# A change to a kernel

A Trainium2 kernel in raw Bass. Each change is traced through the code before it is run; then its result is given, and at the end why.

## The inputs

From the reference program:

~~~python
D_MODEL = 1024
BATCH = 1
SEQ = 512
DEPTH = 2
N_MIXERS = 2
N_NSA_LAYERS = (DEPTH + N_MIXERS - 1) // N_MIXERS
N_SSD_LAYERS = DEPTH // N_MIXERS
NSA_HEADS = 16
NSA_HEAD_DIM = 64
NSA_KV_GROUPS = 4
NSA_HEADS_PER_GROUP = NSA_HEADS // NSA_KV_GROUPS
COMP_BLOCK = 32
COMP_STRIDE = 16
COMP_HIDDEN = 256
SEL_BLOCK = 64
N_SELECT = 16
N_LOCAL_BLOCKS = 2
WINDOW = 512
N_BRANCHES = 3
WIN_Q_BLOCK = 128
SEL_Q_BLOCK = 16
NSA_Q_DIM = NSA_HEADS * NSA_HEAD_DIM
NSA_KV_DIM = NSA_KV_GROUPS * NSA_HEAD_DIM
NSA_PROJ_DIM = NSA_Q_DIM + 2 * N_BRANCHES * NSA_KV_DIM + NSA_HEADS * N_BRANCHES
SSD_EXPAND = 2
SSD_D_INNER = SSD_EXPAND * D_MODEL
SSD_HEAD_DIM = 64
SSD_HEADS = SSD_D_INNER // SSD_HEAD_DIM
SSD_GROUPS = 4
SSD_STATE = 128
SSD_CONV = 4
SSD_CHUNK = 128
SSD_CONV_DIM = SSD_D_INNER + 2 * SSD_GROUPS * SSD_STATE
SSD_PROJ_DIM = SSD_D_INNER + SSD_CONV_DIM + SSD_HEADS
FFN_HIDDEN = 2816
FFN_CONV = 3
RMS_EPS = 1e-6
NEG_INF = -1e30
SEL_FORCE = 1e9
DEPTH_2 = 1
CHUNK = 64
def setup_inputs(seed=0):
    out = dict(first_inputs(seed))
    for name, value in second_inputs(seed + 1).items():
        if name != "x":
            out[name + "_2"] = value
    return out
def setup_inputs(seed=0):
    import zlib
    import numpy as np
    out = dict(_drawn_inputs(seed))
    spreads = {}
    factors = {'ssd_conv_b': 3.601, 'ssd_d': 3.685, 'ada_b_2': 3.679, 'norm_gains_2': 8.0}
    for name, (base, spread) in spreads.items():
        noise = np.random.default_rng([zlib.crc32(name.encode()), seed]).standard_normal(out[name].shape)
        drawn = base * np.exp(spread * noise) if base else spread * noise
        out[name] = __import__('jax').numpy.asarray(drawn.astype(out[name].dtype))
    for name, factor in factors.items():
        out[name] = (out[name] * factor).astype(out[name].dtype)
    return out
~~~

## The kernel

This version passes the check below. Parts that the changes do not touch are left out, as marked.

~~~python
from contextlib import ExitStack
import numpy as np
import concourse.bass as bass
from concourse import mybir
F32 = mybir.dt.float32
F32R = mybir.dt.float32r
ALU = mybir.AluOpType
ACT = mybir.ActivationFunctionType
AX = mybir.AxisListType
P = 128
S = 512
NT = S // P
D = 1024
KD = D // P
# ... lines 15 to 17 left out
HD = 64
NQ = 8
NC = (S - 32) // 16 + 1
SH = 32
CH = 24
DT_AT = CH
NZ = 16
# ... lines 25 to 37 left out
SLOTS = 4
RAWS = 3
# ... lines 40 to 47 left out
START, TILES, PARTS, FIRST = {}, {}, {}, {}
PANELS, PLACE, AT = [], [], {}
def order_of(name, n, parts, lead):
    held = HELD if name in SEAMS else 0
# ... lines 52 to 57 stand in the diff
    START[_name], TILES[_name], PARTS[_name], FIRST[_name] = len(PANELS), _n, _parts, _lead
    for _t, _p in order_of(_name, _n, _parts, _lead):
        AT[_name, _t, _p] = len(PANELS)
        PLACE.append((_t, _p))
# ... lines 62 to 74 stand in the diff
    return len(PARTS[name]) - 1
def held_panel(name, t):
    return AT[name, t, last_part(name)]
# ... lines 78 to 85 left out
for _name, _k in OPERANDS:
    XT[_name] = _n
    _n += _k
EV, MV = {}, {}
_n = 0
for _name, _k in [("NSA_IN", 17), ("UP1", 44), ("SSD_IN", 41), ("UP2", 44), ("CONV_IN", 24), ("UP3", 44)]:
    EV[_name] = _n
    _n += _k
MV = {_name: 8 * _n for _n, _name in enumerate(SEAMS)}
HV = {_name: HELD * _n for _n, _name in enumerate(SEAMS)}
RES = {_name: 16 * _n for _n, _name in enumerate(SEAMS)}
# ... lines 97 to 121 left out
COL = {}
_n = 0
for _name, _k in PARAMS:
    COL[_name] = _n
# ... lines 126 to 137 left out
USERS, TURN_AT, PACK_AT, SCORE_AT = [], {}, {}, {}
# ... lines 139 to 153 left out
V_FIRST, GATES, K_FIRST, Q_FIRST = 4, 8, 9, 11
# ... lines 155 to 159 left out
def taken(c):
    return c + 1 if c < V_FIRST else c - 3
Q_PANEL = (11, 12, 13, 14, 17, 18, 19, 20)
K_PANEL = {9: (0, 0), 10: (1, 0), 15: (0, 1), 16: (1, 1)}
class Chain:
    def __init__(self, eng, sem):
        self.eng, self.sem, self.n, self.off = eng, sem, 0, 0
# ... lines 167 to 170 left out
    def wait(self, value=None):
        self.eng.wait_ge(self.sem, self.n + self.off if value is None else value)
def build(nc, w8, w22, xT, params, heads, w_cmp, w_ada, out):
    with ExitStack() as ctx:
        def sem(name):
            return ctx.enter_context(nc.semaphore(name))
        base = [16512]
        def sb(name, shape, dt=F32, at=None):
            size = 4 * int(np.prod(shape[1:]))
            size = (size + 31) // 32 * 32
            if at is None:
                at = base[0]
                base[0] += size
            assert at + size <= 229344, (name, at + size)
            t = nc.alloc_sbuf_tensor_at(name, shape, dt, offset=at)
            where[name] = at
            return t
        where = {}
        h = sb("h", [P, KD, S])
        raw = [sb(f"raw{k}", [P, D]) for k in range(RAWS)]
        whi = [sb(f"whi{k}", [P, D], F32R) for k in range(SLOTS)]
        wlo = [sb(f"wlo{k}", [P, D], F32R) for k in range(SLOTS)]
        rstd_b = sb("rstd_b", [P, S])
        ssum = sb("ssum", [P, S])
        sqr = sb("sqr", [P, 2, S])
        tmp = sb("tmp", [P, 2, S])
# ... lines 197 to 203 stand in the diff
        gmod = sb("gmod", [P, 4, KD])
        root, rt, eps = small[:, 4:8], small[:, 8:12], small[:, 26:27]
        arena = (base[0] + 511) // 512 * 512
        def at(kb):
            return arena + int(kb * 1024)
# ... lines 209 to 220 left out
        WIN = 32
# ... lines 222 to 236 left out
        gtok = sb("gtok", [P, NT, 48], F32, at(125.5))
        stat = sb("stat", [P, 4, 32], F32, at(126.25))
        kct = sb("kct", [P, 2, NC], F32, at(126.75))
        cstat = sb("cstat", [P, 2, 32], F32, at(127))
        cbias = sb("cbias", [P, 4], F32, at(127.25))
# ... lines 242 to 248 stand in the diff
        ada_w = sb("ada_w", [P, ADA_RING, ADA_SLICE], F32, at(22))
        cv = sb("cv", [P, CH, S], F32, at(32))
# ... lines 251 to 260 left out
        rowb = [sb("row0", [P, S], F32, at(112)), sb("row1", [P, S], F32, at(114)),
                sb("row2", [P, S], F32, at(116)), sb("row3", [P, S], F32, where["ssum"])]
        xbuf = [sb("xbuf0", [P, S], F32, at(118.25)), sb("xbuf1", [P, S], F32, at(120.25)),
                sb("xbuf2", [P, S], F32, at(124.25)), sb("xbuf3", [P, S], F32, at(127.25))]
        cum_t = sb("cum_t", [SH, NT, P], F32, at(127.25))
# ... lines 266 to 276 stand in the diff
        yc_lo = sb("yc_lo", [P, KD, S], F32R, at(80))
        m_conv = sb("m_conv", [P, KD, S], F32, at(96))
        cpad = sb("cpad", [P, UP], F32, at(112))
        cyt = sb("cyt", [P, 2, S], F32, at(115))
        cum_rows = nc.dram_tensor("cum_rows", (NT, SH, P), F32, kind="Internal").ap()
        exp_rows = nc.dram_tensor("exp_rows", (NT, SH, P), F32, kind="Internal").ap()
        bank = [ctx.enter_context(nc.psum_tensor(f"bank{k}", [P, 512], F32)) for k in range(8)]
        stat_ps, bc_ps = bank[5], bank[4]
        s_raw = [sem(f"raw_landed{k}") for k in range(RAWS)]
# ... lines 286 to 290 left out
        s_in = sem("inputs_landed")
        s_const = sem("constants_made")
        s_hi = sem("weight_hi_made")
        s_lo = sem("weight_lo_made")
        s_pe = sem("panels_multiplied")
        s_ev = sem("in_tiles_taken")
# ... lines 297 to 317 left out
        s_tap = sem("first_taps_made")
        s_cg = sem("gates_convolved")
# ... lines 320 to 326 stand in the diff
        s_dup = [sem(f"shifted_{n}_landed") for n in "kv"]
        s_cm = sem("compress_matmuls")
# ... lines 329 to 352 left out
        s_mod = sem("modulation_kept")
        s_cacc = sem("conv_sums_made")
# ... lines 355 to 361 stand in the diff
        s_bt = sem("b_kept")
        s_ac = sem("cumsums_made")
# ... lines 364 to 418 left out
        def gates_of(t):
            at_ = 24 * (t // 4) + 3 * (t % 4)
# ... lines 421 to 423 left out
        def in_bank(c):
            return bank[IN_RING[c % 6]]
# ... lines 426 to 438 left out
        def _(sp):
            sp.dma_start(par[:, 0:64], params[:, 0:64]).then_inc(s_gain, 16)
            def load(g):
                src, at_, off, nb = PANELS[g]
# ... lines 443 to 449 stand in the diff
                    sp.wait_ge(s_ada_w[n % ADA_RING], 16 * (n // ADA_RING))
                    sp.wait_ge(s_ada_k, n - ADA_RING + 1)
                sp.dma_start(ada_w[:, n % ADA_RING, :], w_ada[n // KD, n % KD])\
                    .then_inc(s_ada_w[n % ADA_RING], 16)
            def load_tokens(j):
                sp.dma_start(h[:, j, :], xT[:, j, :]).then_inc(s_x[j], 16)
            def store_rows(rows, tile, made, n):
                sp.wait_ge(made, 1)
                sp.dma_start(rows.rearrange("c h t -> h c t"), tile[:, :, :]).then_inc(s_stored, 16)
                sp.wait_ge(s_stored, 16 * n)
# ... lines 460 to 469 left out
            def scan_rows(first, last):
                for U in range(first, last):
                    if U < 8 * NT:
                        spread_row(U)
                    if U == 10:
                        sp.wait_ge(s_cv, 40)
                    if U >= 10:
                        spread_exp_row(U - 2)
            sp.dma_start(raw[0][:, 0:D // 2], w8[0][:, 0:D // 2]).then_inc(s_first, 16)
            load_tokens(1)
            sp.dma_start(raw[0][:, D // 2:D], w8[0][:, D // 2:D]).then_inc(s_raw[0], 16)
            for j in (3, 5, 7):
                load_tokens(j)
            for g, j in ((1, 3), (2, 5)):
                sp.wait_ge(s_x[j], 16)
# ... lines 485 to 495 stand in the diff
                if g == scan_at + 4:
                    store_rows(exp_rows, exp_t, s_erows, 2)
# ... lines 498 to 500 left out
                for half, name in enumerate(("DOWN1", "DOWN2")):
                    k = g - START[name] - 7
                    if 0 <= k < 16:
                        sp.wait_ge(s_pe, START[name])
                        for n in (2 * k, 2 * k + 1):
                            load_ada(KD * ADA_HALF * half + n)
            at_ = RES["DOWN3"]
# ... lines 508 to 584 left out
        def _(pe):
# ... lines 586 to 625 left out
            def product(bk, g, kb, k, last, hi, lo, tok=slice(0, S), split=False):
                w = g % SLOTS
                cols = slice(kb * P, (kb + 1) * P)
                pe.matmul(bk[:, tok], whi[w][:, cols], hi[:, k, tok], start=k == 0, stop=False,
                          skip_group_check=split)
                pe.matmul(bk[:, tok], whi[w][:, cols], lo[:, k, tok], start=False, stop=False,
# ... lines 632 to 637 stand in the diff
                    if t >= 6:
                        pe.wait_ge(s_ev, EV[name] + t - 6 + 1)
# ... lines 640 to 661 left out
                for t in range(first, TILES[name]):
                    for (tile, _), extra in between:
# ... lines 664 to 669 stand in the diff
                        if q is not None and t == first + 1 and kb == KD - 1:
                            spread(q, None)
                        mm = product(in_bank(t), panel(name, t), kb, kb, kb == KD - 1, xhi, xlo)
                    mm.then_inc(s_pe, 1)
            def project_out(name, hi, lo, q, freed, skip=0, only=None, ada=None, between=(), in_tail=()):
# ... lines 675 to 768 left out
            def whole(c, b, halfway=None):
                pe.wait_ge(s_lo, c + 1)
                for kb in range(KD):
                    if halfway is not None and kb == KD // 2:
                        halfway(Q_NSA_PRE, None)
                    mm = product(psum_ap(b), c, kb, kb, kb == KD - 1, xhi, xlo)
                mm.then_inc(s_pe, 1)
            whole(3, 3, spread)
            pe.wait_ge(s_rb, 1)
            for c in range(V_FIRST, V_FIRST + 4):
                pe.wait_ge(s_lo, c + 1)
                w = c % SLOTS
                for kk in range(2):
                    k = 2 * (c - V_FIRST) + kk
                    cols = slice(kk * S, (kk + 1) * S)
                    for t in range(NT):
                        tk = slice(t * P, (t + 1) * P)
                        bk = bank[4 + t][:, :]
# ... lines 787 to 790 left out
            def compress_in(kv):
                pe.wait_ge(s_w1, 16 * (kv + 1))
                pe.wait_ge(s_dup[kv], 64)
                pe.wait_ge(s_ev, kv + 1)
                w1, dup = (w1_k, dk) if kv == 0 else (w1_v, dv)
                for hh in range(2):
                    for m in range(16):
                        at_ = (m % 8) * (WIN + 2) + m // 8
                        mm = pe.matmul(bank[kv][:, hh * 132:(hh + 1) * 132], w1[:, m, hh * P:(hh + 1) * P],
                                       dup[:, :, at_:at_ + WIN + 1], start=m == 0, stop=m == 15)
                mm.then_inc(s_cm, 1)
            w2 = [par[:, COL["w2"] + kv * P:COL["w2"] + (kv + 1) * P].rearrange("p (a d) -> p a d", a=2)
# ... lines 803 to 809 stand in the diff
            pe.wait_ge(s_gelu, 2)
# ... lines 811 to 816 left out
            pe.wait_ge(s_ev, taken(GATES))
            whole(K_FIRST + 1, 2)
            pe.wait_ge(s_gelu, 4)
            for g in range(4):
                for hh in range(2):
                    mm = pe.matmul(bank[5][:, g * HD:(g + 1) * HD],
# ... lines 823 to 831 stand in the diff
            whole(Q_FIRST + 1, 7)
            def scores(s):
                (t, qt), j = step_of(s), s // 16
                n = (qt + 1) * P
                if s % 4 == 0:
                    pe.wait_ge(s_ev, taken(Q_PANEL[t]))
                for r in range(2):
                    for a in range(2):
                        rows, g = slice(a * HD, (a + 1) * HD), 2 * r + a
# ... lines 841 to 844 left out
            def compressed_scores(t):
# ... lines 846 to 848 left out
                for qt in range(NT):
                    for a in range(2):
                        rows = slice(a * HD, (a + 1) * HD)
# ... lines 852 to 854 left out
            def turn(s, unit):
                qt, n = step_of(s)[1], TURN_AT[s] + unit
                turn_bank_free(pe, n)
                for k, g in enumerate(turned_units(s)[unit]):
                    pe.wait_ge(s_P, 4 * s + g + 1)
                    for kb in range(qt + 1):
                        at_ = (k * (qt + 1) + kb) * P
# ... lines 862 to 923 left out
            def tail_norm(q, name):
# ... lines 925 to 936 stand in the diff
                for c in range(NT):
                    mm = pe.matmul(bank[5][0:SH, c * P:(c + 1) * P], dtk[:, c, 1, :], usum[:, :],
# ... lines 939 to 1019 left out
            def scan_ahead():
                pe.wait_ge(s_cv, 24)
                pe.wait_ge(s_ev, EV["SSD_IN"] + 39)
                turn_b(0)
                turn_x(0)
# ... lines 1025 to 1031 stand in the diff
                c, g = G // 4, G % 4
                if G >= 2:
# ... lines 1034 to 1037 left out
                if G == 0:
                    pe.wait_ge(s_ev, EV["UP2"])
# ... lines 1040 to 1053 left out
            project_out("SSD_OUT", yhi, ylo, Q_SSD_POST, scan_left,
                        between=[(3, step(spread_ready, 2)), (4, last_sums), (6, step(spread_ready, 3))])
# ... lines 1056 to 1077 left out
        def _(act):
            chain = Chain(act, s_act)
            def weight_hi(g):
# ... lines 1081 to 1086 stand in the diff
                act.activation(whi[g % SLOTS][:, 0:n], raw[g % RAWS][:, 0:n], ACT.Copy).then_inc(s_hi, 1)
            def stats_root(q, half=None):
                act.wait_ge(s_stat, NORM[q, half])
                act.activation(root[:, few(half)], stat_bank(q, half)[:, few(half)], ACT.Sqrt, scale=1.0 / D,
                               bias=eps).then_inc(s_sqrt, 1)
            def stats_keep(q):
                act.wait_ge(s_bc, NORM[q, None])
                act.activation(rstd_b[:, :], bc_ps[:, :], ACT.Copy).then_inc(s_rb, 1)
# ... lines 1095 to 1186 left out
            act.activation(whi[0][:, 0:half], raw[0][:, 0:half], ACT.Copy).then_inc(s_first_hi, 1)
            act.wait_ge(s_gain, 16)
            for j in range(KD):
                act.wait_ge(s_x[j], 16)
                act.activation(xhi[:, j, :], h[:, j, :], ACT.Copy, scale=col("gains", j)).then_inc(s_xh, 1)
                if j == 1:
                    act.wait_ge(s_raw[0], 16)
                    act.activation(whi[0][:, half:D], raw[0][:, half:D], ACT.Copy).then_inc(s_hi, 1)
            for g in range(1, 4):
                weight_hi(g)
# ... lines 1197 to 1203 stand in the diff
            act.wait_ge(s_w1, 16)
            act.dma_start(w1_v[:, :, :], w_cmp[1]).then_inc(s_w1, 16)
            act.wait_ge(s_const, 1)
            stats_root(Q_NSA_PRE)
            weight_hi(4)
# ... lines 1209 to 1211 left out
            for kv, dup in enumerate((dk, dv)):
                act.wait_ge(s_pos, 2 * kv + 2)
# ... lines 1214 to 1220 left out
            def gelu(kv):
                act.wait_ge(s_cbias, kv + 1)
                for hh in range(2):
                    src = bank[kv][:, hh * 132:(hh + 1) * 132].rearrange("p (g c) -> p g c", c=33)[:, :, 0:32]
                    if kv:
                        dst, src = hv[:, hh, :, :, :], src.unsqueeze(2).to_broadcast([P, 4, NT, 32])
                    else:
                        dst = hg[:, hh, :, :]
                    act.activation(dst, src, ACT.Gelu_apprx_tanh,
                                   bias=cbias[:, 2 * kv + hh:2 * kv + hh + 1]).then_inc(s_gelu, 1)
            gelu(0)
# ... lines 1232 to 1240 stand in the diff
                act.wait_ge(s_nb, 1 + s)
                for g in heads_:
                    act.activation(pbuf[:, s % 3, g, 0:n], pbuf[:, s % 3, g, 0:n], ACT.Exp, scale=QSCALE,
                                   bias=stat[:, b, 4 + g:5 + g], accum_out=stat[:, b, 8 + g:9 + g])\
                        .then_inc(s_e, 1)
            def compressed_exps(t):
                act.wait_ge(s_cd, t + 1)
                p = pcmp[:, t % 2, :, :, 0:NC].rearrange("p a q c -> p (a q) c")
                act.activation(p, p, ACT.Exp, scale=QSCALE).then_inc(s_ce, 1)
            def keep_turned(s):
# ... lines 1251 to 1253 left out
                for u, gs in enumerate(turned_units(s)):
                    at_ = TURN_AT[s] + u
# ... lines 1256 to 1259 left out
                if s % 4 == 0:
                    t, at_ = s // 4, PACK_AT[s // 4]
# ... lines 1262 to 1291 left out
            def ssd_tap(c):
# ... lines 1293 to 1295 left out
                act.activation(cacc[:, c % 2, :], spad[:, 3:3 + S], ACT.Identity,
                               scale=col("ssd_w", 4 * c + 3), bias=col("ssd_b", c)).then_inc(s_tap, 1)
            def ssd_silu(c):
                if c > DT_AT:
                    act.wait_ge(s_ev, EV["SSD_IN"] + c + 1)
                    dst = zb[:, c - DT_AT - 1, :]
                else:
                    act.wait_ge(s_cacc, c + 1)
                    dst = cv[:, c, :]
                act.activation(dst, cacc[:, c % 2, :], ACT.Silu).then_inc(s_cv, 1)
# ... lines 1306 to 1318 stand in the diff
                    act.wait_ge(s_stored, 32)
                elif G == 2:
                    act.wait_ge(s_pe, START["SSD_OUT"])
# ... lines 1322 to 1355 left out
            for c in range(1, 41):
                if c == 2:
                    weight_hi(st + c + 1 + SLOTS)
                if 3 < c < 39:
                    weight_hi(st + c + SLOTS)
                if c < DT_AT:
                    ssd_tap(c)
                    ssd_silu(c - 1)
                elif c == DT_AT:
# ... lines 1365 to 1371 stand in the diff
                c, g = G // 4, G % 4
                act.wait_ge(s_dec, 1)
# ... lines 1374 to 1385 left out
            def group_roots(g):
                act.wait_ge(s_gs, 4 * (NT - 1) + g + 1)
                act.activation(gst[:, 1, 4 * g:4 * g + 4], stat_ps[:, 4 * g:4 * g + 4], ACT.Sqrt,
                               scale=1.0 / (4 * P), bias=eps).then_inc(s_gr, 1)
# ... lines 1390 to 1461 left out
            for c in range(44):
# ... lines 1463 to 1468 left out
                else:
                    weight_hi(START["UP3"] + c + SLOTS)
                    act.wait_ge(s_hid, base_t + c // 2 + 1)
                    act.activation(hid_hi[:, c // 2, :], hid[:, :], ACT.Copy).then_inc(s_xh, 1)
# ... lines 1473 to 1477 left out
        def _(dve):
            chain = Chain(dve, s_dve)
            def weight_lo(g):
# ... lines 1481 to 1486 stand in the diff
            def inverse_root(q, half=None):
                dve.wait_ge(s_sqrt, NORM[q, half])
                dve.reciprocal(rt[:, few(half)], root[:, few(half)]).then_inc(s_rt, 1)
# ... lines 1490 to 1667 left out
            for j in range(KD):
                operand_lo("NSA_IN", j, lambda k: col("gains", k))
                if j == 2:
                    dve.wait_ge(s_hi, 1)
                    dve.tensor_tensor(wlo[0][:, half:D], raw[0][:, half:D], whi[0][:, half:D].bitcast(F32),
                                      ALU.subtract).then_inc(s_lo, 1)
# ... lines 1674 to 1681 stand in the diff
                dve.tensor_copy(to, pos.rearrange("p (q m j) -> p q m j", q=2, m=8)).then_inc(s_pos, 1)
            def by_phase(x):
                return x.rearrange("p (t m q) -> p q m t", m=8, q=2)
            def nsa_take(c, b):
                dve.wait_ge(s_pe, c + 1)
                if c < V_FIRST:
                    to = stg[:, c, :, :].rearrange("p q (m t) -> p q m t", m=8)[:, :, :, 0:WIN]
                    dve.tensor_tensor(to, by_phase(bank[b][:, :]), by_phase(rstd_b[:, :]), ALU.mult)\
# ... lines 1690 to 1696 stand in the diff
                    dst, rows = qb[:, Q_PANEL.index(c), :], P
                dve.tensor_tensor(dst, bank[b][0:rows, :], rstd_b[0:rows, :], ALU.mult).then_inc(s_ev, 1)
            def compress_bias(kv):
                dve.wait_ge(s_cm, kv + 1)
                dve.tensor_copy(cbias[:, 2 * kv:2 * kv + 2],
                                bank[kv][:, 0:264].rearrange("p (a n) -> p a n", a=2)[:, :, 32]).then_inc(s_cbias, 1)
# ... lines 1703 to 1726 left out
            nsa_take(K_FIRST + 1, 2)
            weight_lo(K_FIRST + 1 + SLOTS)
            dve.wait_ge(s_cm, 4)
            dve.wait_ge(s_vz, 1)
            for qt in range(NT):
# ... lines 1732 to 1740 stand in the diff
            weight_lo(Q_FIRST + SLOTS)
            def masked(s):
# ... lines 1743 to 1745 left out
                for g in range(4):
                    dve.wait_ge(s_S, 4 * s + g + 1)
                    dve.tensor_tensor_reduce(pbuf[:, s % 3, g, 0:n], bank[g][:, 0:n], mbig[:, S - n:S], 1.0,
                                             -3e38, ALU.add, ALU.max, stat[:, b, g:g + 1]).then_inc(s_sc, 1)
                dve.wait_ge(s_sc, 4 * s + 4)
                dve.tensor_scalar(stat[:, b, 4:8], stat[:, b, 0:4], -QSCALE, None, ALU.mult).then_inc(s_nb, 1)
            def scaled(s):
# ... lines 1753 to 1757 left out
                at_ = 24 * (t // 4) + 3 * (t % 4) + 1
# ... lines 1759 to 1828 left out
            chain.wait()
            ffn_up("UP1", 0, XT["DOWN1"], 0, Q_F1_PRE)
            project_out("DOWN1", m_x, Q_F1_POST, 0)
            plain_seam("DOWN1", m_x, Q_F1_POST, lambda j: col("gains", 24 + j), "SSD_IN",
# ... lines 1833 to 1838 stand in the diff
                if c > DT_AT:
                    dve.wait_ge(s_cv, max(DT_AT, c - 2))
# ... lines 1841 to 1843 left out
                dve.tensor_tensor(out_, in_bank(c)[:, :], rstd_b[:, :], ALU.mult).then_inc(s_ev, 1)
            def ssd_convolve(c):
                dve.wait_ge(s_tap, 44 + c + 1)
                for tap in (2, 1, 0):
# ... lines 1848 to 1850 left out
                    if tap:
                        chain(ins)
                        chain.wait()
                    else:
                        ins.then_inc(s_cacc, 1)
# ... lines 1856 to 1890 stand in the diff
                if c:
# ... lines 1892 to 1921 left out
            def keep_state(G):
# ... lines 1923 to 1928 left out
                else:
                    dve.wait_ge(s_sm, G - 4 + 1)
                    dve.tensor_tensor(state[:, hs, :], state[:, hs, :], pr, ALU.add).then_inc(s_stk, 1)
            weight_lo(st + SLOTS + 1)
            stats(Q_SSD_PRE)
# ... lines 1934 to 1943 stand in the diff
                        .then_inc(s_rows, 1)
                if c == DT_AT + 14:
                    dve.wait_ge(s_ac, 2)
                    sums = bank[5][:, 0:2 * NT * SH].rearrange("p (a c h) -> p a c h", a=2, c=NT)
                    chain(dve.tensor_copy(acs[:, 0, :, :], sums[:, 0, :, :]))
                    chain(dve.tensor_copy(acs[:, 2, :, :], sums[:, 1, :, :]))
                    chain.wait()
                    dve.tensor_tensor(acs[:, 1, :, :], acs[:, 2, :, :], acs[:, 0, :, :], ALU.subtract)\
# ... lines 1952 to 1959 stand in the diff
                    dve.wait_ge(s_pe, st + c + 1)
# ... lines 1961 to 1967 left out
                if 3 < c < 40:
# ... lines 1969 to 1976 stand in the diff
            dve.wait_ge(s_cv, 38)
            def inverse_roots(g):
                cols = slice(4 * g, 4 * g + 4)
                dve.wait_ge(s_gr, g + 1)
                dve.reciprocal(gst[:, 2, cols], gst[:, 1, cols]).then_inc(s_gn, 1)
# ... lines 1982 to 2143 left out
            for j in range(KD):
# ... lines 2145 to 2151 left out
                if j % 2:
                    dve.wait_ge(s_add, RES["DOWN3"] + KD + j + 1)
                    dve.tensor_tensor(h[:, j, tok], bufs, h[:, j, tok], ALU.add).then_inc(s_hd, 1)
def pack(inputs):
    v = {k: np.asarray(a) for k, a in inputs.items()}
# ... lines 2157 to 2162 stand in the diff
        return w.reshape(2 * f // P, P, k // 2)
    def paired(a, b):
        return np.stack([panels(a), panels(b)], 1).reshape(2 * a.shape[1] // P, P, a.shape[0])
    w = v["nsa_w_in"][0]
    q = w[:, :D].reshape(D, 2, 2, 4, HD).transpose(0, 1, 3, 2, 4).reshape(D, D)
    kv = w[:, D:D + 6 * 256].reshape(D, 6, 256)
    gates = w[:, D + 6 * 256:]
    vv = np.concatenate([kv[:, 3], kv[:, 5]], 1).reshape(4, 2, P, 512).transpose(0, 2, 1, 3).reshape(4, P, 1024)
    nsa_out = v["nsa_w_out"][0].reshape(2, 2, 4, HD, D).transpose(0, 2, 1, 3, 4).reshape(D, D)
    sw = v["ssd_w_in"][0]
    di = NZ * P
    order = np.concatenate([np.arange(di, di + 1024), np.arange(di)])
    dt = sw[:, 2 * di + 1024:]
    cw = v["conv_w_in_2"][0]
# ... lines 2177 to 2187 stand in the diff
    w22 = np.concatenate([panels(down[0]), panels(down[1]), panels(v["ffn_w_down_2"][0])])
    def cols(a):
        return a.reshape(-1, P).T
    def taps(a, tiles):
        return a.reshape(a.shape[0], tiles, P).transpose(2, 1, 0).reshape(P, -1)
    def pair_cols(a):
        return np.stack([a[..., FH:].reshape(-1, KF, P), a[..., :FH].reshape(-1, KF, P)], 2).reshape(-1, 2 * FH)
    par = np.concatenate(
# ... lines 2196 to 2199 left out
        + [cols(np.repeat(v["ssd_d"][0], HD)), cols(v["ssd_norm_w"][0]), cols(v["c_2"][0]), cols(v["ada_b_2"][0]),
           v["nsa_cmp_w2"][0].reshape(2, 2, P, HD).transpose(2, 0, 1, 3).reshape(P, 256),
           taps(v["conv_w_2"][0], KD),
# ... lines 2203 to 2209 stand in the diff
def kernel(**inputs):
    import concourse.bacc as bacc
# ... lines 2212 to 2214 left out
    for name, a in pack(inputs).items():
        arrays[name] = np.ascontiguousarray(a)
        args.append(nc.dram_tensor(name, arrays[name].shape, F32, kind="ExternalInput").ap())
# ... lines 2218 to 2221 left out
~~~

## The check

Each version is built for the chip and then run in the instruction-level simulator with its race detector on. The run must end, and the outputs must be finite and agree with the reference within bounds. A version can fail by a data race, a semaphore race, a deadlock, NaN or inf, wrong values, a read of memory that it has not written, or a refusal by the build. The simulator fills memory that was never written with NaN and refuses most reads of bytes that still belong to an earlier tile.

## Change 1, to the kernel above

~~~diff
--- before.py
+++ after.py
@@ -52,6 +52,7 @@
     order = [(t, p) for p in range(len(parts)) for t in range(lead)]
     order += [(t, p) for t in range(lead, n - held) for p in range(len(parts))]
     return order + [(t, p) for p in range(len(parts)) for t in range(n - held, n)]
+NARROW = {("NSA_IN", 8): 4, ("SSD_IN", CH): 2}
 SEAMS = ["NSA_OUT", "DOWN1", "SSD_OUT", "DOWN2", "CONV_OUT", "DOWN3"]
 _at8 = _at22 = 0
 for _name, _n, _parts, _lead in PHASES:
@@ -62,13 +63,14 @@
         if _parts is THIRDS:
             PANELS.append(("w22", _at22 + _t, *_parts[_p]))
         else:
-            PANELS.append(("w8", _at8 + _t * len(_parts) + _p, 0, 8))
+            PANELS.append(("w8", _at8 + _t * len(_parts) + _p, 0, NARROW.get((_name, _t), 8)))
     if _parts is THIRDS:
         _at22 += _n
     else:
         _at8 += _n * len(_parts)
 TOTAL = len(PANELS)
 N8, N22 = _at8, _at22
+GATE_PANEL, DT_PANEL = AT["NSA_IN", 8, 0], AT["SSD_IN", CH, 0]
 def panel(name, t, p=0):
     return AT[name, t, p]
 def last_part(name):
@@ -197,7 +199,6 @@
         ident = sb("ident", [P, P])
         ones = sb("ones", [P, P])
         par = sb("par", [P, NPAR])
-        hpar = sb("hpar", [SH, 4])
         small = sb("small", [P, 32])
         csil = sb("csil", [P, KD])
         mod = sb("mod", [P, 48])
@@ -242,7 +243,9 @@
         rowok = sb("rowok", [P, 1], F32, at(127.3125))
         vz = sb("vz", [P, NT, 4, HD], F32, where["sqr"])
         ptc = sb("ptc", [P, 2, 2, P], F32, where["ssum"])
-        gt = sb("gt", [48, S], F32, where["tmp"])
+        gt = sb("gt", [P, S], F32, where["tmp"])
+        w_gate = sb("w_gate", [P, KD, 64], F32, at(120.25))
+        sel2 = sb("sel2", [P, 48], F32, at(122.5))
         hg = sb("hg", [P, 2, 4, 32], F32, where["tmp"] + 2048)
         hv = sb("hv", [P, 2, 4, NT, 32], F32, at(44))
         ada_acc = sb("ada_acc", [P, 2, ADA_SLICE], F32, at(16))
@@ -266,11 +269,14 @@
         exp_t = sb("exp_t", [SH, NT, P], F32, at(124.25))
         spad = sb("spad", [P, UP], F32, at(116))
         cacc = sb("cacc", [P, 2, S], F32, at(118.25))
-        dtt = sb("dtt", [SH, 2, S], F32, at(122.25))
+        w_dt = sb("w_dt", [P, KD, SH], F32, at(112))
+        dsum = sb("dsum", [P, S], F32, at(114))
+        sel4 = sb("sel4", [P, SH], F32, at(125))
+        hpar = sb("hpar", [P, 4, SH], F32, at(125.25))
         dtk = sb("dtk", [P, NT, 2, SH], F32, at(126.25))
         acs = sb("acs", [P, 3, NT, SH], F32, at(122.25))
         gst = sb("gst", [P, 3, 4 * NT], F32, at(124))
-        dw = sb("dw", [SH, 5, S], F32, at(102))
+        dw = sb("dw", [P, 5, NT, SH], F32, at(102))
         cc = sb("cc", [P, KD, S], F32, at(32))
         cy = sb("cy", [P, KD, S], F32, at(48))
         yc_hi = sb("yc_hi", [P, KD, S], F32R, at(64))
@@ -320,7 +326,9 @@
         s_sg = sem("gates_silu")
         s_hid = sem("hidden_made")
         s_gate = sem("gates_sigmoid")
-        s_gtp = sem("gates_turned")
+        s_gtp = sem("gates_summed_by_token")
+        s_sel = sem("selectors_made")
+        s_heads = sem("heads_landed")
         s_v = sem("v_panels_taken")
         s_pos = sem("positions_placed")
         s_w1 = sem("compress_w1_landed")
@@ -355,7 +363,7 @@
         s_cv = sem("conv_silu_made")
         s_dt = sem("dt_steps")
         s_dta = sem("dt_act_steps")
-        s_dtp = sem("dt_turned")
+        s_dtp = sem("dt_summed_by_token")
         s_dtk = sem("dt_kept")
         s_xtp = sem("x_turned")
         s_xd = sem("x_dt_made")
@@ -443,7 +451,7 @@
                 if g >= RAWS:
                     sp.wait_ge(s_raw[g % RAWS], 16 * (g // RAWS))
                     sp.wait_ge(s_lo, g - RAWS + 1)
-                panel_of = w8[at_] if src == "w8" else w22[at_][:, off * P:(off + nb) * P]
+                panel_of = (w8 if src == "w8" else w22)[at_][:, off * P:(off + nb) * P]
                 sp.dma_start(raw[g % RAWS][:, 0:nb * P], panel_of).then_inc(s_raw[g % RAWS], 16)
             def load_ada(n):
                 if n >= ADA_RING:
@@ -485,11 +493,14 @@
                 load(g)
             sp.wait_ge(s_x[KD - 1], 16)
             sp.dma_start(par[:, 64:NPAR], params[:, 64:NPAR]).then_inc(s_in, 16)
-            sp.dma_start(hpar[:, 0:2], heads).then_inc(s_in, 16)
             sp.dma_start(pos_t[:, :], params[:, NPAR:NPAR + NPOS]).then_inc(s_in, 16)
             scan_at = START["SSD_OUT"]
             for g in range(RAWS, TOTAL):
                 load(g)
+                if g == START["SSD_IN"] + 8:
+                    sp.wait_ge(s_pe, START["SSD_IN"])
+                    sp.dma_start(hpar[:, 0:2, :].rearrange("p a h -> p (a h)"), heads.to_broadcast([P, 2 * SH]))\
+                        .then_inc(s_heads, 16)
                 if g == scan_at + 2:
                     store_rows(cum_rows, cum_t, s_rows, 1)
                     scan_rows(0, 4)
@@ -632,6 +643,11 @@
                           skip_group_check=split)
                 return pe.matmul(bk[:, tok], wlo[w][:, cols], hi[:, k, tok], start=False, stop=last,
                                  skip_group_check=split)
+            def dt_tile(bk):
+                for kb in range(KD):
+                    cg = slice(SH * (kb % 4), SH * (kb % 4) + SH)
+                    mm = pe.matmul(bk[cg, :], w_dt[:, kb, :], h[:, kb, :], start=kb < 4, stop=kb >= KD - 4)
+                return mm
             def project_in(name, q, freed, between=(), in_head=(), third=None):
                 def tile_free(t):
                     pe.wait_ge(s_lo, panel(name, t) + 1)
@@ -664,6 +680,9 @@
                         if tile == t:
                             extra()
                     tile_free(t)
+                    if panel(name, t) == DT_PANEL:
+                        dt_tile(in_bank(t)).then_inc(s_pe, 1)
+                        continue
                     for kb in range(KD):
                         if q is not None and t == first + 1 and kb == 2:
                             sums_before(q)
@@ -803,7 +822,11 @@
                   for kv in range(2)]
             compress_in(0)
             pe.wait_ge(s_ev, taken(2))
-            whole(GATES, 2)
+            pe.wait_ge(s_lo, GATES + 1)
+            for kb in range(KD):
+                cg = slice(64 * (kb % 2), 64 * (kb % 2) + 64)
+                mm = pe.matmul(bank[2][cg, :], w_gate[:, kb, :], h[:, kb, :], start=kb < 2, stop=kb >= KD - 2)
+            mm.then_inc(s_pe, 1)
             compress_in(1)
             pe.wait_ge(s_ev, taken(3))
             whole(K_FIRST, 3)
@@ -823,9 +846,11 @@
                                    hv[:, hh, g, :, :].rearrange("p q c -> p (q c)"),
                                    w2[1][:, hh, :], start=hh == 0, stop=hh == 1)
             mm.then_inc(s_cm, 1)
-            pe.wait_ge(s_gate, 1)
+            pe.wait_ge(s_ev, taken(GATES))
+            pe.wait_ge(s_sel, 1)
             for t in range(NT):
-                mm = pe.transpose(bank[6][:, t * 48:(t + 1) * 48], gt[:, t * P:(t + 1) * P], ident[0:48, 0:48])
+                mm = pe.matmul(bank[6][:, t * 48:(t + 1) * 48], gt[:, t * P:(t + 1) * P], sel2[:, :],
+                               start=True, stop=True)
             mm.then_inc(s_gtp, 1)
             pe.wait_ge(s_ev, taken(K_FIRST))
             whole(Q_FIRST, 3)
@@ -925,12 +950,11 @@
                 return [((2, 2), step(sums_after, q, TAIL)), ((2, 4), step(spread_after, q, TAIL, name))]
             project_in("UP1", Q_F1_PRE, out_banks_left("NSA_OUT"), in_head=tail_norm(Q_NSA_POST, "NSA_OUT"))
             project_out("DOWN1", hid_hi, hid_lo, Q_F1_POST, in_ring_left("UP1", "DOWN1"), ada=0)
-            def turn_dt():
-                pe.wait_ge(s_dt, 8)
+            def dt_by_token():
+                pe.wait_ge(s_ev, EV["SSD_IN"] + DT_AT + 1)
                 for t in range(NT):
-                    for r in range(2):
-                        mm = pe.transpose(bank[5][:, (2 * t + r) * SH:(2 * t + r + 1) * SH],
-                                          dtt[:, r, t * P:(t + 1) * P], ident[0:SH, 0:SH])
+                    mm = pe.matmul(bank[5][:, t * SH:(t + 1) * SH], dsum[:, t * P:(t + 1) * P], sel4[:, :],
+                                   start=True, stop=True)
                 mm.then_inc(s_dtp, 1)
             def cumulate_rows():
                 pe.wait_ge(s_dtk, 1)
@@ -1025,7 +1049,7 @@
                 products_cb(0)
                 turn_x(1)
             project_in("SSD_IN", Q_SSD_PRE, modulated_kept, in_head=tail_norm(Q_F1_POST, "DOWN1"),
-                       between=[((DT_AT + 8, 0), turn_dt), ((DT_AT + 11, 0), cumulate_rows),
+                       between=[((DT_AT + 2, 0), dt_by_token), ((DT_AT + 11, 0), cumulate_rows),
                                 ((DT_AT + 13, 0), cumulate), ((40, 0), scan_ahead)])
             products_cb(1)
             for G in range(4 * NT):
@@ -1081,6 +1105,9 @@
                 if g >= TOTAL:
                     return
                 n = PANELS[g][3] * P
+                if g in (GATE_PANEL, DT_PANEL):
+                    act.activation(small[:, 14:15], par[:, 0:1], ACT.Copy).then_inc(s_hi, 1)
+                    return
                 act.wait_ge(s_raw[g % RAWS], 16 * (g // RAWS + 1))
                 if g >= SLOTS:
                     act.wait_ge(s_pe, g - SLOTS + 1)
@@ -1197,7 +1224,7 @@
             act.dma_start(w1_k[:, :, :], w_cmp[0]).then_inc(s_w1, 16)
             for j in range(KD):
                 square(h[:, j, :], j, s_pa, 0)
-            act.wait_ge(s_in, 48)
+            act.wait_ge(s_in, 32)
             chain(act.activation(csil[:, :], par[:, COL["c"]:COL["c"] + KD], ACT.Silu))
             chain.wait()
             act.activation(csil[:, 0:1], csil[:, 0:1], ACT.Copy).then_inc(s_csil, 1)
@@ -1232,9 +1259,11 @@
             weight_hi(GATES + SLOTS)
             gelu(1)
             weight_hi(K_FIRST + SLOTS)
-            act.wait_ge(s_ev, taken(GATES))
-            act.activation(gt[:, :], gt[:, :], ACT.Sigmoid).then_inc(s_gate, 1)
-            for c in range(K_FIRST + 1, 13):
+            weight_hi(K_FIRST + 1 + SLOTS)
+            act.wait_ge(s_gtp, 1)
+            act.activation(gtok[:, :, :].rearrange("p t n -> p (t n)"), bank[6][:, 0:NT * 48], ACT.Sigmoid)\
+                .then_inc(s_gate, 1)
+            for c in range(K_FIRST + 2, 13):
                 weight_hi(c + SLOTS)
             def exps(s, heads_):
                 n, b = (step_of(s)[1] + 1) * P, s % 4
@@ -1306,13 +1335,13 @@
             def softplus(part):
                 if part == 0:
                     act.wait_ge(s_dt, 1)
-                    act.activation(dw[:, 1, :], dw[:, 0, :], ACT.Abs).then_inc(s_dta, 1)
+                    act.activation(dw[:, 1, :, :], dw[:, 0, :, :], ACT.Abs).then_inc(s_dta, 1)
                     act.wait_ge(s_dta, 1)
-                    act.activation(dw[:, 1, :], dw[:, 1, :], ACT.Exp, scale=-1.0).then_inc(s_dta, 1)
-                    act.activation(hpar[:, 2:3], hpar[:, 1:2], ACT.Exp).then_inc(s_dta, 1)
+                    act.activation(dw[:, 1, :, :], dw[:, 1, :, :], ACT.Exp, scale=-1.0).then_inc(s_dta, 1)
+                    act.activation(hpar[:, 2, :], hpar[:, 1, :], ACT.Exp).then_inc(s_dta, 1)
                 elif part == 2:
                     act.wait_ge(s_dt, 2)
-                    act.activation(dw[:, 3, :], dw[:, 2, :], ACT.Ln).then_inc(s_dta, 1)
+                    act.activation(dw[:, 3, :, :], dw[:, 2, :, :], ACT.Ln).then_inc(s_dta, 1)
             def segment_exps(G):
                 c, g = G // 4, G % 4
                 if G == 1:
@@ -1365,7 +1394,7 @@
                     ssd_silu(c - 1)
                 else:
                     ssd_silu(c)
-                    softplus(c - DT_AT - 1)
+                    softplus(c - DT_AT - 3)
                     if c == 38:
                         first_exps()
             def decay_x(G):
@@ -1481,6 +1510,13 @@
                 if g >= TOTAL:
                     return
                 n = PANELS[g][3] * P
+                if g in (GATE_PANEL, DT_PANEL):
+                    to, gain0 = (w_gate, 0) if g == GATE_PANEL else (w_dt, 32)
+                    dve.wait_ge(s_raw[g % RAWS], 16 * (g // RAWS + 1))
+                    dve.tensor_tensor(to[:, :, :], raw[g % RAWS][:, 0:n].rearrange("p (k f) -> p k f", k=KD),
+                                      par[:, COL["gains"] + gain0:COL["gains"] + gain0 + KD].unsqueeze(2)
+                                      .to_broadcast([P, KD, n // KD]), ALU.mult).then_inc(s_lo, 1)
+                    return
                 dve.wait_ge(s_hi, g + 1)
                 dve.tensor_tensor(wlo[g % SLOTS][:, 0:n], raw[g % RAWS][:, 0:n],
                                   whi[g % SLOTS][:, 0:n].bitcast(F32), ALU.subtract).then_inc(s_lo, 1)
@@ -1674,8 +1710,9 @@
             for g in range(1, 4):
                 weight_lo(g)
             square_sums(0, 0)
-            dve.wait_ge(s_in, 48)
+            dve.wait_ge(s_in, 32)
             dve.wait_ge(s_const, 1)
+            dve.tensor_tensor(sel2[:, :], ident[:, 0:48], ident[:, 64:112], ALU.add).then_inc(s_sel, 1)
             for c in range(V_FIRST):
                 pos = pos_t[:, 32 * (c // 2):32 * (c // 2) + 32]
                 to = stg[:, c, :, :].rearrange("p q (m t) -> p q m t", m=8)[:, :, :, WIN:WIN + 2]
@@ -1690,7 +1727,7 @@
                         .then_inc(s_ev, 1)
                     return
                 if c == GATES:
-                    dst, rows = gt[:, :], 48
+                    dst, rows = gt[:, :], P
                 elif c in K_PANEL:
                     dst, rows = kb_[:, K_PANEL[c][0], K_PANEL[c][1], :], P
                 else:
@@ -1732,9 +1769,7 @@
                 rows = slice(32 * qt, 32 * qt + NC)
                 ins = dve.tensor_copy(vz[rows, qt, :, :].rearrange("p g d -> p (g d)"), bank[5][rows, 0:4 * HD])
             ins.then_inc(s_kv, 1)
-            dve.wait_ge(s_gtp, 1)
-            chain(dve.tensor_copy(gtok[:, :, :].rearrange("p t n -> p (t n)"), bank[6][:, 0:NT * 48]))
-            chain.wait()
+            dve.wait_ge(s_gate, 1)
             dve.tensor_scalar(gtok[:, 0, 0:48:3], gtok[:, 0, 0:48:3], rowok[:, 0:1], None, ALU.mult)\
                 .then_inc(s_gk, 1)
             nsa_take(Q_FIRST, 3)
@@ -1833,6 +1868,7 @@
                        lambda j: col("gains", 32 + j), 2 * KD, 2 * (KD - 1))
             st, ev = START["SSD_IN"], EV["SSD_IN"]
             chain(dve.memset(spad[:, 0:3], 0.0))
+            chain(dve.tensor_reduce(sel4[:, :], ident[:, :].rearrange("p (j h) -> p h j", j=4), AX.X, ALU.add))
             chain.wait()
             def ssd_evacuate(c):
                 dve.wait_ge(s_pe, st + c + 1)
@@ -1856,35 +1892,35 @@
                 dve.wait_ge(s_cacc, c + 1)
             def softplus(part):
                 if part == 0:
-                    dve.wait_ge(s_ev, ev + DT_AT + 1)
-                    chain(dve.tensor_scalar(dw[:, 4, :], dw[:, 0, :], hpar[:, 0:1], None, ALU.add))
-                    chain.wait()
-                    dve.tensor_copy(dw[:, 0, :], dw[:, 4, :]).then_inc(s_dt, 1)
+                    dve.wait_ge(s_dtp, 1)
+                    dve.tensor_tensor(dw[:, 0, :, :], bank[5][:, 0:NT * SH].rearrange("p (t h) -> p t h", t=NT),
+                                      hpar[:, 0, :].unsqueeze(1).to_broadcast([P, NT, SH]), ALU.add).then_inc(s_dt, 1)
                 elif part == 1:
                     dve.wait_ge(s_dta, 3)
-                    dve.tensor_scalar(dw[:, 2, :], dw[:, 1, :], 1.0, None, ALU.add).then_inc(s_dt, 1)
+                    dve.tensor_scalar(dw[:, 2, :, :], dw[:, 1, :, :], 1.0, None, ALU.add).then_inc(s_dt, 1)
                     dve.wait_ge(s_dt, 2)
-                    chain(dve.tensor_scalar(dw[:, 4, :], dw[:, 2, :], 1.0, 1e-30, ALU.subtract, ALU.max))
+                    chain(dve.tensor_scalar(dw[:, 4, :, :], dw[:, 2, :, :], 1.0, 1e-30, ALU.subtract, ALU.max))
                 elif part == 2:
                     chain.wait()
-                    chain(dve.reciprocal(dw[:, 4, :], dw[:, 4, :]))
+                    chain(dve.reciprocal(dw[:, 4, :, :], dw[:, 4, :, :]))
                     chain.wait()
-                    dve.tensor_tensor(dw[:, 4, :], dw[:, 4, :], dw[:, 1, :], ALU.mult).then_inc(s_dt, 1)
+                    dve.tensor_tensor(dw[:, 4, :, :], dw[:, 4, :, :], dw[:, 1, :, :], ALU.mult).then_inc(s_dt, 1)
                 else:
                     dve.wait_ge(s_dt, 3)
                     dve.wait_ge(s_dta, 4)
-                    chain(dve.tensor_tensor(dw[:, 3, :], dw[:, 3, :], dw[:, 4, :], ALU.mult))
-                    chain(dve.tensor_scalar(dw[:, 2, :], dw[:, 2, :], 1.0, None, ALU.is_equal))
+                    chain(dve.tensor_tensor(dw[:, 3, :, :], dw[:, 3, :, :], dw[:, 4, :, :], ALU.mult))
+                    chain(dve.tensor_scalar(dw[:, 2, :, :], dw[:, 2, :, :], 1.0, None, ALU.is_equal))
                     chain.wait()
-                    dve.tensor_tensor(dw[:, 2, :], dw[:, 2, :], dw[:, 1, :], ALU.mult).then_inc(s_dt, 1)
+                    dve.tensor_tensor(dw[:, 2, :, :], dw[:, 2, :, :], dw[:, 1, :, :], ALU.mult).then_inc(s_dt, 1)
                     dve.wait_ge(s_dt, 4)
-                    dve.tensor_tensor(dw[:, 3, :], dw[:, 3, :], dw[:, 2, :], ALU.add).then_inc(s_dt, 1)
+                    dve.tensor_tensor(dw[:, 3, :, :], dw[:, 3, :, :], dw[:, 2, :, :], ALU.add).then_inc(s_dt, 1)
                     dve.wait_ge(s_dt, 5)
-                    dve.scalar_tensor_tensor(out=dtt[:, 0, :], in0=dw[:, 0, :], scalar=0.0, in1=dw[:, 3, :],
+                    dve.scalar_tensor_tensor(out=dtk[:, :, 0, :], in0=dw[:, 0, :, :], scalar=0.0, in1=dw[:, 3, :, :],
                                              op0=ALU.max, op1=ALU.add).then_inc(s_dt, 1)
-                    dve.tensor_scalar(hpar[:, 3:4], hpar[:, 2:3], -1.0, None, ALU.mult).then_inc(s_dt, 1)
+                    dve.tensor_scalar(hpar[:, 3, :], hpar[:, 2, :], -1.0, None, ALU.mult).then_inc(s_dt, 1)
                     dve.wait_ge(s_dt, 7)
-                    dve.tensor_scalar(dtt[:, 1, :], dtt[:, 0, :], hpar[:, 3:4], None, ALU.mult).then_inc(s_dt, 1)
+                    dve.tensor_tensor(dtk[:, :, 1, :], dtk[:, :, 0, :],
+                                      hpar[:, 3, :].unsqueeze(1).to_broadcast([P, NT, SH]), ALU.mult).then_inc(s_dtk, 1)
             def x_dt(G):
                 c, k = G // 4, G % 4
                 dve.wait_ge(s_xtp, G + 1 + min(c + 1, NT - 1))
@@ -1934,10 +1970,6 @@
             weight_lo(st + SLOTS + 2)
             dve.wait_ge(s_rb, KEPT[Q_SSD_PRE])
             for c in range(41):
-                if c == DT_AT + 9:
-                    dve.wait_ge(s_dtp, 1)
-                    dve.tensor_copy(dtk[:, :, :, :].rearrange("p t r h -> p (t r h)"), bank[5][:, 0:NT * 2 * SH])\
-                        .then_inc(s_dtk, 1)
                 if c == DT_AT + 12:
                     dve.wait_ge(s_ac, 1)
                     dve.tensor_copy(cum_t[:, :, :].rearrange("h c t -> h (c t)"), bank[5][0:SH, :])\
@@ -1952,8 +1984,7 @@
                         .then_inc(s_acv, 1)
                 if c == DT_AT:
                     dve.wait_ge(s_pe, st + c + 1)
-                    dve.tensor_tensor(dw[:, 0, :], in_bank(c)[0:SH, :], rstd_b[0:SH, :], ALU.mult)\
-                        .then_inc(s_ev, 1)
+                    dve.tensor_tensor(dsum[:, :], in_bank(c)[:, :], rstd_b[:, :], ALU.mult).then_inc(s_ev, 1)
                     weight_lo(st + c + SLOTS)
                     continue
                 if c == 40:
@@ -1969,8 +2000,8 @@
                     weight_lo(st + c + SLOTS)
                 if c < DT_AT:
                     ssd_convolve(c)
-                elif c < DT_AT + 5:
-                    softplus(c - DT_AT - 1)
+                elif DT_AT + 3 <= c < DT_AT + 7:
+                    softplus(c - DT_AT - 3)
             causal_cb(1)
             weights(1)
             x_dt(1)
@@ -2157,6 +2188,12 @@
     def panels(w):
         k, f = w.shape
         return w.reshape(k // P, P, f // P, P).transpose(2, 1, 0, 3).reshape(f // P, P, k)
+    def narrow(w, width):
+        k, f = w.shape
+        out = np.zeros((1, P, k // P, P), w.dtype)
+        out.reshape(1, P, -1)[0, :, 0:k // P * width].reshape(P, k // P, width)[:, :, 0:f] = (
+            w.reshape(k // P, P, f).transpose(1, 0, 2))
+        return out.reshape(1, P, k)
     def halves(w):
         k, f = w.shape
         w = w.reshape(2, k // 2 // P, P, f // P, P).transpose(3, 0, 2, 1, 4)
@@ -2177,11 +2214,11 @@
     up, down = v["ffn_w_up"], v["ffn_w_down"]
     gu = v["ffn_w_gate_up_2"][0]
     w8 = np.concatenate(
-        [panels(kv[:, 0]), panels(kv[:, 1]), vv, panels(np.concatenate([gates, gates, gates[:, :32]], 1)),
+        [panels(kv[:, 0]), panels(kv[:, 1]), vv, narrow(gates, 64),
            panels(kv[:, 2])[0:1], panels(kv[:, 4])[0:1], panels(q)[0:4], panels(kv[:, 2])[1:2], panels(kv[:, 4])[1:2],
            panels(q)[4:8], panels(nsa_out),
            paired(up[0][:, FH:], up[0][:, :FH]),
-           panels(sw[:, di:2 * di + 1024][:, order]), panels(np.concatenate([dt] * 4, 1)), panels(sw[:, :di]),
+           panels(sw[:, di:2 * di + 1024][:, order]), narrow(dt, SH), panels(sw[:, :di]),
            halves(v["ssd_w_out"][0]), paired(up[1][:, FH:], up[1][:, :FH]),
            panels(cw[:, D:2 * D]), panels(cw[:, 2 * D:]), panels(cw[:, :D]), panels(v["conv_w_out_2"][0]),
            paired(gu[:, :FH], gu[:, FH:])])
@@ -2203,7 +2240,7 @@
            np.concatenate([v["nsa_cmp_pos"][0].reshape(2, 2, 8, 2, HD).transpose(4, 0, 3, 2, 1).reshape(HD, 64)] * 2)], 1)
     return {
         "w8": w8, "w22": w22, "xT": v["x"][0].T.reshape(KD, P, S).transpose(1, 0, 2), "params": par,
-        "heads": np.stack([v["ssd_dt_bias"][0], v["ssd_a_log"][0]], 1),
+        "heads": np.concatenate([v["ssd_dt_bias"][0], v["ssd_a_log"][0]])[None, :],
         "w_cmp": v["nsa_cmp_w1"][0].reshape(2, 16, P, 256).transpose(0, 2, 1, 3),
         "w_ada": v["ada_w_2"][0].reshape(KD, P, ADA_SLICES, ADA_SLICE).transpose(2, 0, 1, 3),
     }
~~~

### Trace

1. The hunks, in the diff's order.
 - `NARROW`, `PANELS`, `GATE_PANEL`, `DT_PANEL`: panel widths 4 (512 columns) for the gates and 2 (256 columns) for dt.
 - `hpar` moves from its own `[SH,4]` space to `[P,4,SH]` at 125.25.
 - `gt` grows to 128 rows. New buffers are `w_gate` (120.25), `sel2` (122.5), `w_dt` (112), `dsum` (114) and `sel4` (125). `dw` is reshaped and `dtt` removed.
 - Semaphores `s_sel` and `s_heads` are new; `s_gtp` and `s_dtp` are relabelled.
 - SP: w8 is sliced, and the heads DMA moves to `g == START["SSD_IN"] + 8`, incrementing `s_heads`. Waits of `s_in` drop from 48 to 32.
 - PE: column-tiled fp32 products for the gates (bank 2) and dt; token sums into banks 6 and 5.
 - ACT: `weight_hi` stub for two panels; Sigmoid from bank 6; softplus two turns later.
 - DVE: `weight_lo` builds `w_gate`/`w_dt`; `sel2`, `sel4`, `dsum`; softplus by token.
 - `pack`: `narrow`, and `heads` becomes `[1,64]`.

2. Panel bytes. The gates need 8*64 = 512 columns, nb = 4; dt needs 8*32 = 256, nb = 2. `narrow` fills the first `k // P * width` columns in (k, f) order, matching `rearrange("p (k f) -> p k f", k=KD)`. Columns 48..63 of each gate block are zeros from `np.zeros`. Layout agrees.

3. Raw slot reuse: can SP overwrite raw while the gain product reads it? Panel 8 uses raw[2]. Panel 11 waits `s_lo >= 9`, and the ninth `s_lo` is the gain product itself. ACT no longer reads raw for this panel, so its early `s_hi` is harmless. whi[0] is reused by panel 12 after `s_pe >= 9`. Ordered.

4. Column tiles. Gates: kb 0 starts partitions 0..63 and kb 1 starts 64..127, whole quadrants each. dt: kb 0..3 start at 0, 32, 64 and 96. The Trainium skill states that `first_mm` clears only the bank and quadrants written, so neither start disturbs another group. Stops at kb 6,7 and 4..7 match.

5. Values. `sel2[p,n]` is 1 for p = n and p = 64+n, so the matmul adds the two halves of `gt`. `sel4[p,h]` sums ident over j, giving 1 where p % 32 = h. Both reproduce the full contraction by token. The gains enter through `w_gate`/`w_dt`, and rstd enters in `nsa_take` and `dsum`.

6. Gate order: does ACT block on `s_gtp` while PE needs ACT? Before the wait ACT issues `weight_hi(14)`, which needs `s_pe >= 11`; panel 10 is multiplied earlier, by `whole(K_FIRST + 1, 2)`. PE then needs the fourth gelu, already issued by ACT, plus `taken(GATES)` = 6 and `s_sel`. `sel2` comes from DVE after `s_const`, well ahead. DVE then waits `s_gate`. No cycle appears in the printed lines. ACT reads bank 6 after `s_gtp`, and DVE's edit of `gtok` follows `s_gate`.

7. dt order on PE. At c = 24 `dt_tile` increments `s_pe`; DVE writes `dsum` and increments `s_ev` to EV+25. At (26,0) `dt_by_token` waits for that and writes bank 5. `sel4` precedes through `chain.wait()` ahead of that same increment. DVE's part 0 runs at c = 27 after `s_dtp`; parts end at c = 30. `cumulate_rows` at 35 waits `s_dtk`, which now comes from the last multiply. That multiply waits `s_dt >= 7`: 1, 2, 3, 4, 5, then two more make 7. The former 8 was awaited by `turn_dt`, now gone.

8. ACT softplus: c - 27 is 0 at c = 27 and 2 at c = 29. Negative arguments match neither branch. `s_dta` reaches 3 then 4, as DVE expects.

9. Space over time. `exp_t` (124.25 to 126.25) covers `sel4` and `hpar`, but the printed ACT loop reaches `first_exps()` at c = 38, after the c = 30 uses. `dtk` at 126.25 takes 1 KiB, ending at 127.25. Earlier tenants of 112..126 are partly in left-out lines, so no verdict rests on them.

10. Who orders the `hpar` read after its load? The old load used `s_in` with `wait_ge(s_in, 48)`, covering params, heads and positions. The new waits are 32, covering only the remaining two. The new load is `sp.dma_start(hpar[:, 0:2, :]..., heads.to_broadcast([P, 2 * SH])).then_inc(s_heads, 16)`. `s_heads` is a new name, so every wait on it must be an added line. The added lines hold its declaration and its increment, and no `wait_ge(s_heads, ...)`.

11. Does another wait carry that order? DVE part 0 has only `dve.wait_ge(s_dtp, 1)` before reading `hpar[:, 0, :]`. `s_dtp` comes from PE, behind `s_ev`, behind panels and `s_raw`. Those raw loads include panels issued by SP after the heads DMA, on the same queue. The Trainium skill states that completion is not FIFO per issuing engine and that a later DMA's semaphore says nothing about an earlier one's other engines. So a landed later panel does not prove that `hpar` landed. ACT's `activation(hpar[:, 2, :], hpar[:, 1, :], ACT.Exp)` waits `s_dt` and `s_dta` only and has the same gap. SP waits on nothing of `s_heads` either, so no transitive edge exists.

12. Timing does not close it. The DMA is issued around panel 8 of SSD_IN and read around panel 27, so the values would probably be right when read. A detector of ordering still sees a DMA write and two engine reads with no edge between them.

13. Weighing. Step 10's race lies on every schedule, as no wait exists at all. Uninitialised or late data (NaN) would need a very slow DMA, so it ranks below. The selectors, the column tiles and the panel counts held in the printed lines. The forecast is a data race on `hpar`, between the heads DMA and the softplus reads on DVE and ACT.

Verdict before the run: it fails with a data race (chance of passing: 4 in 100).

### Result

The version passed the check. It also gave the right result on a Trainium2 chip.

## Why change 1 passed

A near version read memory that it had not written, or went out of bounds:

~~~text
RuntimeError: Attempt to read data for sbuf tensor mcmp_96 (id: 53) accessed memory that's potentially conflicting with
  - sel4_139 (line 187, 
~~~

From that version to this one:

~~~diff
--- before.py
+++ after.py
@@ -1713,5 +1713,4 @@
             dve.wait_ge(s_in, 32)
             dve.wait_ge(s_const, 1)
-            chain(dve.tensor_reduce(sel4[:, :], ident[:, :].rearrange("p (j h) -> p h j", j=4), AX.X, ALU.add))
             dve.tensor_tensor(sel2[:, :], ident[:, 0:48], ident[:, 64:112], ALU.add).then_inc(s_sel, 1)
             for c in range(V_FIRST):
@@ -1870,4 +1869,5 @@
             st, ev = START["SSD_IN"], EV["SSD_IN"]
             chain(dve.memset(spad[:, 0:3], 0.0))
+            chain(dve.tensor_reduce(sel4[:, :], ident[:, :].rearrange("p (j h) -> p h j", j=4), AX.X, ALU.add))
             chain.wait()
             def ssd_evacuate(c):
~~~

The riskiest new order is `hpar`: its DMA increments `s_heads`, and no printed line waits on it. A later wait carries the order. SP calls `load(g)` before that DMA, so panel `START["SSD_IN"] + 9` and all later panels, including dt's, follow it on the same queue. For `DT_PANEL`, DVE runs `dve.wait_ge(s_raw[g % RAWS], 16 * (g // RAWS + 1))` before softplus reads `hpar`.

The Trainium skill ("DMA: Bandwidth & Descriptors") says that a semaphore increment lands only after every earlier write from its SDMA engine. Both transfers have 128 partitions outermost, so by its rule k = 16: a full 16 covers the heads writes on all engines. The clean run agrees; how the detector models this is not shown.

The near version tests the overlay of `sel4` at 125. It ran the `sel4` `tensor_reduce` beside `sel2`, during NSA, and a read of `mcmp` then met bytes that `sel4` had claimed, as the message says. This version writes `sel4` next to `chain(dve.memset(spad[:, 0:3], 0.0))`, after DOWN1, and `chain.wait()` follows. The rule about overlaid bytes comes from the message; `mcmp`'s address is not printed.

The trace in hindsight. Step 11 went wrong. It said "a landed later panel does not prove that `hpar` landed". The skill's counterexample is a later k = 1 DMA behind an earlier k = 16 one. The step never counted k: `hpar[:, 0:2, :]` and `raw[g % RAWS][:, 0:nb * P]` both span 128 partitions, giving 16 and 16. With the strongly ordered increment, the later full count does cover the earlier writes.

Step 10's observation, no printed wait on `s_heads`, is right, but a missing wait on one semaphore is not a missing order. Steps 12 and 13 inherit the error; "every schedule" was unfounded. Step 6 also miscounts: `taken(GATES)` is 8 - 3 = 5, not 6, though its argument about order does not rest on that number.

Step 9 compared `sel4` and `hpar` only with `exp_t`. The printed `gtok` at 125.5 and `xbuf2` at 124.25 also overlap `hpar`, and no step asked why the `sel4` write stands after DOWN1, which the near version shows to matter. `sp.wait_ge(s_pe, START["SSD_IN"])` before the heads DMA holds back the `hpar` write and also went unexamined.

To carry over. When a DMA on the sync or scalar queue gets a semaphore that nobody waits on, compute k for it and for later DMAs on the same queue that the reader does wait on: a later full count with k = 16 covers an earlier k = 16, while a later k = 1 does not. When a constant moves into overlaid space, check that its first write comes after the last read of the earlier tenant.
